# A change to a kernel

A Trainium2 kernel in raw Bass. Each change is traced through the code before it is run; then its result is given, and at the end why.

## The inputs

From the reference program:

~~~python
D_MODEL = 1024
BATCH = 1
SEQ = 256
DEPTH = 2
DEC_BATCH = 8
DEC_SEQ = 8
PAST_LEN = 1024
PAGE_SIZE = 128
H_A = 4
DK_A = 64
DV_A = 128
RET_CHUNK = 128
H_B = 4
DH_B = 64
DIL_PATTERNS = ((128, 1), (512, 4), (2048, 16))
WIN_MAX = 2048
H_C = 4
DQK_C = 32
DV_C = 64
H_X = 4
DH_X = D_MODEL // H_X
N_MEM = 256
D_FF = 2816
N_BUCKETS = 32
MAX_DISTANCE = 128
BLOCK = 128
ROPE_BASE = 10000.0
LN_EPS = 1e-5
RMS_EPS = 1e-6
NEG_INF = -1e30
DEEPNORM_ALPHA = (2 * DEPTH) ** 0.25
DEEPNORM_BETA = (8 * DEPTH) ** -0.25
IN_SPLITS = (H_A * DK_A, H_A * DK_A, H_A * DV_A, H_A * DV_A, H_B * DH_B, H_B * DH_B, H_B * DH_B, H_C * 2 * DQK_C, H_C * 2 * DQK_C, H_C * DV_C)
D_IN = sum(IN_SPLITS)
D_MIX = H_A * DV_A + H_B * DH_B + H_C * DV_C
kernel_name = "hybrid_ret_dilated_diff_step"
~~~

The reference program's inputs, by name, type and shape:

~~~text
x_prompt: float32 [1, 256, 1024]
x_sample: float32 [8, 8, 1024]
mem_prompt: float32 [1, 256, 1024]
cache_diff_k: float32 [80, 2, 128, 4, 64]
cache_diff_v: float32 [80, 2, 128, 4, 64]
cache_win_k: float32 [8, 2, 1024, 4, 64]
cache_win_v: float32 [8, 2, 1024, 4, 64]
state_ret: float32 [8, 2, 4, 64, 128]
cache_mem_k: float32 [8, 2, 256, 4, 256]
cache_mem_v: float32 [8, 2, 256, 4, 256]
page_table: int32 [8, 8]
w_in: float32 [2, 1024, 3072]
w_out: float32 [2, 1024, 1024]
diff_lambda: float32 [2, 4, 32]
diff_subln_g: float32 [2, 64]
rel_bias: float32 [32, 8]
w_xq: float32 [2, 1024, 1024]
w_xk: float32 [2, 1024, 1024]
w_xv: float32 [2, 1024, 1024]
w_xo: float32 [2, 1024, 1024]
ffn1_in: float32 [2, 1024, 5632]
ffn1_out: float32 [2, 2816, 1024]
ffn2_in: float32 [2, 1024, 5632]
ffn2_out: float32 [2, 2816, 1024]
ln_g: float32 [2, 4, 1024]
ln_b: float32 [2, 4, 1024]
~~~

## The kernel

This version passes the check below. Parts that the changes do not touch are left out, as marked.

~~~python
import math
from contextlib import ExitStack
import numpy as np
import concourse.bass as bass
from concourse import mybir
F32 = mybir.dt.float32
F32R = mybir.dt.float32r
I32 = mybir.dt.int32
ALU = mybir.AluOpType
ACT = mybir.ActivationFunctionType
AX = mybir.AxisListType
P = 128
D = 1024
KD = D // P
SEQ, DB, DT = 256, 8, 8
NS = DB * DT
T = SEQ + NS
L = 2
PAST, PAGE = 1024, 128
NPG = PAST // PAGE
# ... lines 21 to 28 left out
ALPHA = (2 * L) ** 0.25
# ... lines 30 to 32 left out
XSCALE = 256.0 ** -0.5
# ... lines 34 to 39 left out
H_FM, H_TM, H_OUT, H_MK, H_MV, H_XQ, H_XO = 0, 8, 24, 32, 40, 48, 56
assert SLOTS % RING == 0
MIXER = [(k, i) for k in ("diff_dec", "win_dec", "win_pro", "diff_pro") for i in range(4)]
CROSS = [(k, i) for k in ("cross_dec", "cross_pro") for i in range(4)]
ITEMS = MIXER + CROSS
# ... lines 45 to 50 left out
class Signal:
    def __init__(self, sem, per_layer, first=0):
        self.sem, self.per_layer, self.first = sem, per_layer, first
    def upto(self, layer, n):
        return layer * self.per_layer + (self.first + n)
def view(ap, dims):
    ap = ap[:]
    return bass.AP(ap.tensor, ap.offset, [list(ap.ap[0])] + [list(d) for d in dims])
def build(nc, a, o):
    ctx = ExitStack()
    with ctx:
# ... lines 62 to 65 left out
        def signal(name, per_layer, first=0):
            return Signal(sem(name), per_layer, first)
        ring = sb("ring", [P, RING, 2048])
        cache_at = nc.sbuf_base
        cache = sb("cache", [P, 4, 2048])
        xT_at = nc.sbuf_base
        x_pad = sb("xT", [P, KD * T + 64])
        yT = sb("yT", [P, KD, T])
        tok_at = nc.sbuf_base
        tok = sb("tok", [P, 3, 1024])
        xT = x_pad[:, 0:KD * T].rearrange("p (k t) -> p k t", k=KD)
# ... lines 77 to 102 left out
        heads_w = sb("heads_w", [64, 256])
        token_d = sb("token_d", [P, 4, NS])
        token_w = sb("token_w", [64, 4, NS])
        gate = sb("gate", [P, 2, T])
        params = sb("params", [P, L, 130])
        cur = sb("cur", [P, 130])
        subg = sb("subg", [P, L, 64])
        curg = sb("curg", [P, 64])
# ... lines 111 to 113 left out
        mean_var = sb("mean_var", [P, 3, 2])
        lnst = sb("lnst", [P, 3, 3])
        pt = sb("pt", [1, DB * NPG], I32)
        ps = ctx.enter_context(nc.psum_tensor("ps", [P, 8, 512], F32))
# ... lines 118 to 123 left out
        x_high, x_low = (t[:, 0:KD * T].rearrange("p (k t) -> p k t", k=KD) for t in (xh_pad, xl_pad))
# ... lines 125 to 136 left out
        tflat = tok[:, :, :].rearrange("p a b -> p (a b)")
        rp = [tflat[:, 768 * i:768 * (i + 1)].rearrange("p (g h d) -> p g h d", g=3, h=8) for i in range(4)]
        ytok = tflat[:, 0:2304].rearrange("p (g c) -> p g c", g=3)
        qc = tflat[:, 0:2048].rearrange("p (c b r) -> p c b r", c=KD, b=DB)
        prob = [arena[:, 0:1088], arena[:, 1088:2176]]
        pT = [arena[:, 2176:3328], arena[:, 3328:4480]]
        kd = arena[:, 0:512].rearrange("p (g h d) -> p g h d", g=2, h=HX)
        qTp = arena[:, 512:1024].rearrange("p (c t) -> p c t", c=2)
        kTp = arena[:, 1024:1536].rearrange("p (c t) -> p c t", c=2)
        qTs = arena[0:64, 1536:1792].rearrange("p (h t) -> p h t", h=HX)
        kTs = arena[0:64, 1792:2048].rearrange("p (h t) -> p h t", h=HX)
# ... lines 148 to 173 left out
        v_ready = [signal(f"v_ready{i}", 16 * (4 * NPG + 8)) for i in range(2)]
# ... lines 175 to 183 left out
        cur_done = signal("cur_done", 1)
# ... lines 185 to 189 left out
        lo_x = signal("lo_x", 16)
# ... lines 191 to 198 left out
        res_done = signal("res_done", 32)
        tok_psum = signal("tok_psum", 8)
# ... lines 201 to 208 stand in the diff
        fm_psum = signal("fm_psum", 4)
        fm_done = signal("fm_done", 8)
# ... lines 211 to 216 left out
        e_done = signal("e_done", NI)
        p_done = signal("p_done", NI)
        t_psum = signal("t_psum", NB)
        t_done = signal("t_done", NB)
        o_psum = signal("o_psum", NI)
        o_done = signal("o_done", NI)
        rt_psum = signal("rt_psum", 4)
        rt_act = signal("rt_act", 2)
        rt_dve = signal("rt_dve", 2)
        k_decayed = signal("k_decayed", 1)
# ... lines 227 to 246 left out
        qx_psum = signal("qx_psum", 4)
# ... lines 248 to 253 left out
        def banks(b, r0, r1, n):
            return view(ps[r0:r1, b, 0:1], [[1, n]])
        def layer_of(ap, l):
            return ap[bass.ds(l, 1)].rearrange("a p c -> (a p) c")
        def half_done(eng, l, q):
# ... lines 259 to 261 left out
            for s, first, before in ((out_psum, H_XO, 4), (qx_psum, H_XQ, 0), (mv_psum, H_MV, 0), (mk_psum, H_MK, 0),
                                     (out_psum, H_OUT, 0), (tm_psum, H_TM, 0), (fm_psum, H_FM, 0)):
                if q >= first:
                    eng.wait_ge(s.sem, s.upto(l, before + (q - first) // 2 + 1))
                    return
        passed = {e: sem(f"passed_{e}") for e in ("sp", "pe", "dve")}
        def wait_apart(eng, name, awaited, value):
            eng.wait_ge(awaited, value)
            eng.sem_inc(passed[name], 1)
# ... lines 271 to 279 left out
        def _(sp):
            for dst, name in BIAS:
                sp.dma_start(dst, a[name]).then_inc(bias_in, 16)
            sp.dma_start(xT[:], a["x"]).then_inc(x_in, 16)
            for dst, name, n in ((lamv, "diff_lambda", L * 128), (subg, "diff_subln_g", L * 64)):
                sp.dma_start(view(dst, [[1, n]]), bass.AP(a[name].tensor, 0, [[0, P], [1, n]])).then_inc(small_in, 16)
# ... lines 286 to 290 left out
            sp.dma_start(hank[:, :, :], bass.AP(a["brow"].tensor, OFF - 255, [[1, P], [NU, NH], [1, 256]])).then_inc(hank_in, 16)
# ... lines 292 to 297 left out
            with sp.Fori(0, L) as l:
# ... lines 299 to 304 left out
                def pages(numbers, what, ready, slot0):
                    for b2 in range(2):
                        for pg in range(NPG):
                            src = a[what][bass.ds(numbers[b2][pg], 1), bass.ds(l, 1)].rearrange("a b p c -> (a b p) c")
                            sp.dma_start(cache[:, slot0 + b2, 256 * pg:256 * pg + 256], src).then_inc(ready[b2].sem, 16)
                def diff_keys(numbers, before):
                    if before:
                        wait_apart(sp, "sp", s_psum.sem, s_psum.upto(l, before))
                    pages(numbers, "dk", k_ready, 0)
                def diff_values(numbers, before):
                    if before:
                        wait_apart(sp, "sp", o_psum.sem, o_psum.upto(l, before))
                    pages(numbers, "dv", v_ready, 2)
                def pair(name, used, before, g, ready, slot0, n):
                    sp.wait_ge(used.sem, used.upto(l, before) + g)
                    for b2 in range(2):
                        src = a[name][bass.ds(l, 1), bass.ds(g * 2 + b2, 1)].rearrange("a b p c -> (a b p) c")
                        sp.dma_start(cache[:, slot0 + b2, 0:n], src).then_inc(ready[b2].sem, 16)
                def win_keys(g):
                    pair("wk", s_psum, 4, g, k_ready, 0, 2 * WK)
                def win_values(g):
                    pair("wv", o_psum, 4, g, v_ready, 2, 2 * WK)
                def cross_keys(g, before):
                    pair("ck", s_psum, before, g, k_ready, 0, 2048)
                def cross_values(g, before):
                    pair("cv", o_psum, before, g, v_ready, 2, 2048)
                def outputs_of_projections():
                    sp.wait_ge(fm_done.sem, fm_done.upto(l, 8))
                    sp.wait_ge(tm_dve.sem, tm_dve.upto(l, 9))
                    sp.dma_start(o["fm"][bass.ds(l, 1)].rearrange("a p c t -> (a p) c t"),
                                 view(fm[:, 2, 0:1], [[4 * T, 2], [1, 2 * T]])).then_inc(out_prj.sem, 16)
                    sp.dma_start(o["tm"][bass.ds(l, 1)].rearrange("a p g c -> (a p) g c"),
                                 view(tmat(0, P, 0, 1536, 1), [[2048, 3], [1, 512]])).then_inc(out_prj.sem, 16)
# ... lines 338 to 341 left out
                for g in range(1, 4):
                    numbers.append(page_numbers(g))
                    diff_keys(numbers[g], g)
                    if g == 1:
                        outputs_of_projections()
                        sp.dma_start(view(s_dec, [[1, 2048]]), layer_of(a["state"], l)).then_inc(st_in.sem, 16)
# ... lines 348 to 351 left out
                with sp.Fori(1, 4) as g:
                    win_keys(g)
                    win_values(g - 1)
                cross_keys(0, 8)
                win_values(3)
                cross_values(0, 8)
                wait_apart(sp, "sp", st_act.sem, st_act.upto(l, 1))
                sp.dma_start(layer_of(o["s_pro"], l), view(s_pro, [[1, 512]])).then_inc(out_st.sem, 16)
                sp.wait_ge(st_dve.sem, st_dve.upto(l, 4))
                sp.dma_start(layer_of(o["s_dec"], l), view(s_dec, [[1, 2048]])).then_inc(out_st.sem, 16)
                sp.wait_ge(y_done.sem, y_done.upto(l, 1))
                sp.wait_ge(out_prj.sem, out_prj.upto(l, 32))
                sp.dma_start(memT, a["memT"]).then_inc(mem_in.sem, 16)
                cross_keys(1, len(MIXER))
                with sp.Fori(2, 4) as g:
                    cross_keys(g, len(MIXER))
                    cross_values(g - 1, len(MIXER))
                cross_values(3, len(MIXER))
                sp.wait_ge(mk_act.sem, mk_act.upto(l, 8))
                sp.dma_start(layer_of(o["mk"], l), view(mkT, [[1, 2048]])).then_inc(out_mem.sem, 16)
                sp.wait_ge(mv_dve.sem, mv_dve.upto(l, 4))
                sp.dma_start(layer_of(o["mv"], l), view(mvt, [[1, 2048]])).then_inc(out_mem.sem, 16)
            sp.wait_ge(x_act.sem, x_act.upto(L - 1, 16))
            sp.wait_ge(x_dve.sem, x_dve.upto(L - 1, 16))
            sp.dma_start(o["x"], xT[:]).then_inc(out_x, 16)
# ... lines 377 to 381 left out
        def _(pool):
# ... lines 383 to 401 left out
        def _(pe):
# ... lines 403 to 419 left out
            mm(ps[:, 2, 0:DT], sel_d, hank_d[:, 1024:1032], start=True, stop=True).then_inc(set_pe, 1)
# ... lines 421 to 424 left out
            mm(ps[0:64, 2, 0:DT], sel_w, hank_w[:, 1024:1032], start=True, stop=True).then_inc(set_pe, 1)
            pe.wait_ge(set_dve, 5)
            with pe.Fori(0, L) as l:
# ... lines 428 to 434 left out
                def ffn_in(u):
                    wait_apart(pe, "pe", lo_x.sem, lo_x.upto(l, 12 * u + 4))
# ... lines 437 to 473 left out
                def half_slot(q):
# ... lines 475 to 486 stand in the diff
                        yield m
                def blocks(q0, high, low, step, groups, banks_of, free, even):
                    for n, bank0 in enumerate(banks_of):
                        for j in range(4):
                            wh, wl = half_slot(q0 + 4 * n + j)
                            if j == 0:
                                free(n)
                            for i in range(2):
                                c = slice(512 * i, 512 * i + 512)
                                for g in range(groups):
                                    at = (2 * j + i) * step + P * g
                                    xh, xl = high[:, at:at + P], low[:, at:at + P]
                                    out, first, end = ps[:, bank0 + g, :], j == 0 and i == 0, j == 3 and i == 1
                                    mm(out, xh, wh[:, c], start=first, stop=False)
                                    mm(out, xh, wl[:, c], start=False, stop=False)
                                    last = mm(out, xl, wh[:, c], start=False, stop=end)
                            last.then_inc((w_used if j % 2 else even).sem, 1)
                def project(u, q0):
                    def free(m):
                        if m >= 2:
                            pe.wait_ge(res_done.sem, res_done.upto(l, 8 * u + m - 1))
                    for m in chunks(q0, x_high, x_low, T, free, out_psum):
                        if m:
# ... lines 510 to 518 stand in the diff
                        for g in range(3):
                            w = min(P, T - P * g)
                            last = tr(ps[:, m % 2, P * g:P * g + w], tok[0:w, g, P * m:P * m + P])
                        last.then_inc(xt_psum.sem, 1)
                def projections():
# ... lines 524 to 530 stand in the diff
                            pe.wait_ge(tm_dve.sem, tm_dve.upto(l, 3 * (n - 1)))
                    blocks(H_TM, xh_pad, xl_pad, T, 3, (2, 5, 2, 5), block_read, tm_psum)
                def memory():
                    pe.wait_ge(lo_mem.sem, lo_mem.upto(l, 2))
                    def free(m):
                        if m >= 2:
                            pe.wait_ge(mk_act.sem, mk_act.upto(l, m - 1))
                    for _ in chunks(H_MK, mem_high, mem_low, 256, free, mk_psum):
# ... lines 539 to 545 left out
                def cache_in(ready, s, b2):
                    r = ready[b2]
                    pe.wait_ge(r.sem, r.upto(l, 16 * (NPG * min(s + 1, 4) + max(s - 3, 0))))
                def scores(i, first):
# ... lines 550 to 573 left out
                    elif kind in ("win_pro", "diff_pro"):
                        maps = 1 if kind == "win_pro" else 2
                        for m in range(maps):
                            r, w = 64 * (n % 2) + 32 * m, 64 // maps
                            q0, k0 = (0, 2) if kind == "win_pro" else (4, 6)
# ... lines 579 to 594 left out
                def transposes(i, first):
# ... lines 596 to 598 left out
                    for b in range(BATCHES[i]):
# ... lines 600 to 614 left out
                        elif kind == "cross_pro":
                            for qb in range(2):
                                for kb in range(2):
                                    last = tr(ps[:, 6, 256 * kb + P * qb:256 * kb + P * qb + P],
                                              p[:, 256 * qb + P * kb:256 * qb + P * kb + P])
# ... lines 620 to 622 left out
                        last.then_inc(t_psum.sem, 1)
                def values(i, first):
                    kind, n = ITEMS[i]
                    t = pT[i % 2]
                    pe.wait_ge(t_done.sem, t_done.upto(l, BEFORE[i] + BATCHES[i]))
                    if i > first:
                        pe.wait_ge(o_done.sem, o_done.upto(l, i))
                    if kind in ("diff_dec", "win_dec"):
                        nk, w, v0 = (8, 64, 256) if kind == "diff_dec" else (6, 32, 0)
                        for b2 in range(2):
                            cache_in(v_ready, n if kind == "diff_dec" else 4 + n, b2)
                            for k in range(nk + 1):
# ... lines 635 to 637 left out
                                else:
                                    lhs, rhs = t[:, at:at + w], cache[:, 2 + b2, 256 * k:256 * k + 256]
# ... lines 640 to 645 left out
                    elif kind == "diff_pro":
                        v = [tmat(0, P, kb, 1792 + 64 * n, 64) for kb in range(2)]
                        mm(ps[:, 7, 0:64], t[:, 0:128], v[0], start=True, stop=True)
                        mm(ps[:, 7, 64:128], t[:, 128:256], v[0], start=True, stop=False)
                        last = mm(ps[:, 7, 64:128], t[:, 256:384], v[1], start=False, stop=True)
                    elif kind == "cross_dec":
                        for c in range(KD):
                            for b2 in range(2):
                                if c == 0:
                                    cache_in(v_ready, 8 + n, b2)
                                for kb in range(2):
                                    q = 64 * kb + 32 * b2 + DT * (c // 2)
                                    last = mm(ps[:, 7, 16 * c + DT * b2:16 * c + DT * b2 + DT],
                                              cache[:, 2 + b2, 1024 * kb + P * c:1024 * kb + P * c + P],
                                              t[:, q:q + DT], start=(kb == 0), stop=(kb == 1))
                    else:
                        for cc in range(2):
                            for kb in range(2):
                                last = mm(ps[:, 7, 256 * cc:256 * cc + 256],
                                          mvt[:, kb, 256 * n + P * cc:256 * n + P * cc + P],
                                          t[:, 256 * kb:256 * kb + 256], start=(kb == 0), stop=(kb == 1))
                    last.then_inc(o_psum.sem, 1)
                def attention(first, end):
                    scores(first, first)
                    for i in range(first, end):
                        if i + 1 < end:
                            scores(i + 1, first)
                        transposes(i, first)
                        values(i, first)
                def retention():
                    pe.wait_ge(o_done.sem, o_done.upto(l, len(MIXER)))
                    for b, at in ((0, 0), (1, 256)):
                        for c in range(2):
# ... lines 679 to 750 left out
                        last.then_inc(y_psum.sem, 1)
                    pe.wait_ge(y_low.sem, y_low.upto(l, 7))
# ... lines 753 to 759 stand in the diff
                pe.wait_ge(tm_dve.sem, tm_dve.upto(l, 9))
                pe.wait_ge(q_built.sem, q_built.upto(l, 1))
                attention(0, len(MIXER))
                retention()
# ... lines 764 to 774 stand in the diff
                pe.wait_ge(o_done.sem, o_done.upto(l, NI))
# ... lines 776 to 781 left out
        def _(act):
            fn = nc.scalar.activation
            act.sem_inc(x_act.sem, 1)
            act.wait_ge(x_in, 16)
            fn(x_high, xT, ACT.Copy).then_inc(hi_x.sem, 4)
            act.wait_ge(set_dve, 2)
            fn(small[:, 4:8], small[:, 0:4], ACT.Exp).then_inc(set_act, 1)
            with act.Fori(0, L) as l:
                def high_weights(f, s, add=0):
# ... lines 791 to 796 left out
                    fn(w_high[:, pos % 2, 0:n], ring[:, pos % RING, 0:n], ACT.Copy).then_inc(hi_w.sem, 1)
                high_weights(0, 0)
                high_weights(0, 1)
                act.wait_ge(cur_done.sem, cur_done.upto(l, 1))
                def ffn_gate(u):
                    def chunk(j, i):
                        act.wait_ge(a_psum.sem, a_psum.upto(l, NF * u + j + 1) + i)
                        fn(gate[:, j % 2, :], ps[:, 2 * (j % 2), 0:T], ACT.Silu).then_inc(silu_done.sem, 1)
# ... lines 805 to 814 left out
                def high_x(u, pair):
# ... lines 816 to 821 stand in the diff
                    if q % 2 == 0:
                        r = w_ready[pos % RING]
                        act.wait_ge(r.sem, r.upto(l, 16 * (pos // RING + 1)))
                    if q in (H_FM, H_FM + 1):
# ... lines 826 to 830 left out
                    fn(m_high[place][:, q % 2, :], ring[:, pos % RING, 1024 * (q % 2):1024 * (q % 2) + 1024], ACT.Copy)\
                        .then_inc(hi_m.sem, 1)
                def norm(u, fill=None, before=()):
                    for q in before:
                        high_half(q)
                    if u == 2:
                        high_weights(1, 0)
                        high_weights(1, 1)
# ... lines 839 to 846 stand in the diff
                        act.wait_ge(xt_psum.sem, xt_psum.upto(l, 8 * u + m + 1))
                        fn(xT[:, m, :], ps[:, 0, 0:T], ACT.Identity, bias=cur[:, 64 + 8 * u + m:65 + 8 * u + m], scale=cur[:, 8 * u + m:8 * u + m + 1]
                           ).then_inc(x_act.sem, 1)
                        if m:
                            high_x(u, m // 2 - 1)
                    high_x(u, 3)
                def memory():
                    for m in range(KD):
# ... lines 855 to 857 left out
                        fn(mkT[:, m, :], ps[:, m % 2, 0:256], ACT.Copy).then_inc(mk_act.sem, 1)
                    for q in range(H_MV + 2, H_XQ + 2):
                        high_half(q)
                def exponentials(i):
# ... lines 862 to 868 left out
                    for j, (r0, r1, at, w) in enumerate(parts):
                        cross = kind[:5] == "cross"
                        src = banks(b0, r0, r1, 512)[:, at:at + w] if cross else p[r0:r1, at:at + w]
                        last = fn(p[r0:r1, at:at + w], src, ACT.Exp, bias=st[r0:r1, 4 + j:5 + j],
                                  scale=XSCALE if cross else 1.0, accum_out=st[r0:r1, 8 + j:9 + j])
# ... lines 874 to 897 left out
                for m in range(8):
                    high_half(H_FM + m + 2)
                    half_done(act, l, H_FM + m)
                    scale = {0: 64 ** -0.5, 2: 32 ** -0.5}.get(m // 2, 1.0)
                    fn(fm[:, m, :], ps[:, m % 2, 0:T], ACT.Copy, scale=scale).then_inc(fm_done.sem, 1)
# ... lines 903 to 905 left out
                for g in range(3):
                    w = min(P, T - P * g)
                    fn(tmat(0, w, g, 1024, 512), ps[0:w, 2 + g, :], ACT.Silu).then_inc(tm_act.sem, 1)
                attention(0, len(MIXER))
                for b, dst, scale in ((0, qTp, 1.0), (1, kTp, 0.125)):
                    act.wait_ge(rt_psum.sem, rt_psum.upto(l, b + 1))
                    fn(view(dst, [[1, 512]]), ps[:, b, :], ACT.Copy, scale=scale).then_inc(rt_act.sem, 1)
# ... lines 913 to 920 left out
                fn(view(s_pro, [[1, 512]]), ps[0:64, 0, :], ACT.Copy).then_inc(st_act.sem, 1)
# ... lines 922 to 924 left out
                fn(small[:, 24:48], small[:, 0:24], ACT.Sqrt).then_inc(rsd_done.sem, 1)
                act.wait_ge(out_st.sem, out_st.upto(l, 32))
                act.wait_ge(y_done.sem, y_done.upto(l, 1))
                for i, c in enumerate((0, 1, 2, 3, 6, 7)):
                    act.wait_ge(y_psum.sem, y_psum.upto(l, i + 1))
                    fn(x_high[:, c, :], ps[:, i % 2, 0:T], ACT.Copy).then_inc(y_high.sem, 1)
                fn(x_high[:, 4:6, :], xT[:, 4:6, :], ACT.Copy).then_inc(y_high.sem, 1)
# ... lines 932 to 934 left out
                for i in range(2):
                    fn(mem_high[:, 4 * i:4 * i + 4, :], memT[:, 4 * i:4 * i + 4, :], ACT.Copy).then_inc(hi_mem.sem, 1)
# ... lines 937 to 939 left out
                for m in range(KD):
# ... lines 941 to 944 left out
                    fn(qc[:, m, :, DT * (m // 2):DT * (m // 2) + DT],
                       ps[:, m % 2, SEQ:T].rearrange("p (b t) -> p b t", b=DB), ACT.Copy).then_inc(qx_act.sem, 1)
# ... lines 947 to 951 left out
        def _(dve):
            V = nc.vector
            dve.sem_inc(x_dve.sem, 1)
# ... lines 955 to 970 left out
            V.tensor_tensor(brow, banks(0, 0, NH, NU), counts, ALU.add).then_inc(set_dve, 1)
# ... lines 972 to 979 left out
            V.tensor_copy(view(bias_pro[:, 0, 0:1], [[1, 2048]]), banks(3, 0, P, 2048)).then_inc(set_dve, 1)
            dve.wait_ge(set_pe, 3)
            V.tensor_copy(bias_dd[:], banks(0, 0, P, PAST))
            V.tensor_tensor(view(bias_dn[:, 0, 0:1], [[DT, 32], [1, DT]]), view(ps[:, 2, 0:1], [[0, 32], [1, DT]]),
                            view(mask_d[:, 0, 0:1], [[1, 32], [0, DT]]), ALU.add).then_inc(set_dve, 1)
# ... lines 985 to 987 left out
            V.tensor_tensor(view(bias_wn[:, 0, 0:1], [[DT, 32], [1, DT]]), view(ps[0:64, 2, 0:1], [[0, 32], [1, DT]]),
                            view(mask_w[:, 0, 0:1], [[1, 32], [0, DT]]), ALU.add).then_inc(set_dve, 1)
            dve.wait_ge(set_act, 1)
            for i in range(L):
                own_step(V.tensor_tensor(params[:, i, 128:129], small[:, 5 + 2 * i:6 + 2 * i], small[:, 4 + 2 * i:5 + 2 * i],
                                         ALU.subtract))
                own_step(V.tensor_tensor(params[:, i, 128:129], params[:, i, 128:129], lconst[:, i:i + 1], ALU.subtract))
                V.scalar_tensor_tensor(params[:, i, 129:130], lconst[:, 5:6], params[:, i, 128:129], lconst[:, 4:5],
                                       ALU.mult, ALU.add)
                own_step(V.tensor_scalar(subg[:, i, :], subg[:, i, :], lconst[:, 2 + i:3 + i], None, ALU.mult))
            dve.wait_ge(const_in, 16 * len(CONSTS))
            with dve.Fori(0, L) as l:
                step = [0]
                def link(ins, alone=False):
                    step[0] += 1
                    ins.then_inc(dve_step.sem, 1)
                    if alone:
                        wait_apart(dve, "dve", dve_step.sem, dve_step.upto(l, step[0]))
                    else:
                        dve.wait_ge(dve_step.sem, dve_step.upto(l, step[0]))
                V.tensor_copy(cur[:], params[:, bass.ds(l, 1), :].rearrange("p a c -> p (a c)"))
                V.tensor_copy(curg[:], subg[:, bass.ds(l, 1), :].rearrange("p a c -> p (a c)")).then_inc(cur_done.sem, 1)
                wait_apart(dve, "dve", cur_done.sem, cur_done.upto(l, 1))
                neglam, sign = cur[:, 128:129], cur[:, 129:130]
                def low_weights(f, s, add=0):
                    pos = (POS_FFN1, POS_FFN2)[f] + s
                    n = 2048 if s < NF else 11 * P
                    dve.wait_ge(hi_w.sem, hi_w.upto(l, FFN_SLOTS * f + s + 1) + add)
                    V.tensor_tensor(w_low[:, pos % 2, 0:n], ring[:, pos % RING, 0:n],
                                    w_high[:, pos % 2, 0:n].bitcast(F32), ALU.subtract).then_inc(lo_w.sem, 1)
                def low_half(q):
                    pos, place = POS_MIX + q // 2, int(q >= H_XO)
                    dve.wait_ge(hi_m.sem, hi_m.upto(l, q + 1))
                    V.tensor_tensor(m_low[place][:, q % 2, :], ring[:, pos % RING, 1024 * (q % 2):1024 * (q % 2) + 1024],
                                    m_high[place][:, q % 2, :].bitcast(F32), ALU.subtract).then_inc(lo_m.sem, 1)
                def low_x(u, pair):
                    dve.wait_ge(hi_x.sem, hi_x.upto(l, 4 * u + pair + 1))
                    c = slice(2 * pair, 2 * pair + 2)
                    V.tensor_tensor(x_low[:, c, :], xT[:, c, :], x_high[:, c, :].bitcast(F32), ALU.subtract)\
                        .then_inc(lo_x.sem, 1)
                def ffn_gate(u, pos0):
                    def chunk(j, i):
# ... lines 1030 to 1032 left out
                        V.tensor_tensor(h, h, ps[:, 2 * (j % 2) + 1:2 * (j % 2) + 2, 0:T], ALU.mult).then_inc(prod_done.sem, 1)
# ... lines 1034 to 1051 left out
                def norm(u, scale, ready, fill=None, after=None):
                    for m in range(KD):
                        ready(m)
                        V.scalar_tensor_tensor(yT[:, m, :], ps[:, m % 2, 0:T], scale, yT[:, m, :], ALU.mult, ALU.add)\
                            .then_inc(res_done.sem, 1)
                        if after:
                            after(m)
                        if m == 6:
                            dve.wait_ge(tok_psum.sem, tok_psum.upto(l, 2 * u + 1))
                            statistics(0)
                    dve.wait_ge(tok_psum.sem, tok_psum.upto(l, 2 * u + 2))
                    link(statistics(1), alone=True)
                    for g in range(3):
                        w = min(P, T - P * g)
                        last = V.bn_aggr(mean_var[0:w, g, :], bn[0:w, g, :, :].rearrange("p a b -> p (a b)"))
                    link(last)
                    V.tensor_scalar(lnst[:, :, 0], mean_var[:, :, 1], LN_EPS, None, ALU.add).then_inc(var_done.sem, 1)
                    dve.wait_ge(sd_done.sem, sd_done.upto(l, u + 1))
# ... lines 1070 to 1096 stand in the diff
                            low_weights(f, NF + 2 * m + 2)
                        dve.wait_ge(w_used.sem, w_used.upto(l, (POS_FFN1, POS_FFN2)[f] + NF + 2 * m + 2))
                    def after(m):
                        if m < KD - 1:
                            low_weights(f, NF + 2 * m + 3)
                    return ready, after
                def square_out(q0):
                    return lambda m: half_done(dve, l, q0 + m)
# ... lines 1105 to 1133 left out
                def maxima(i):
# ... lines 1135 to 1157 left out
                    else:
# ... lines 1159 to 1161 left out
                        V.tensor_scalar(st[0:r1, 4:4 + k], st[0:r1, 0:k], -XSCALE, None, ALU.mult).then_inc(m_done.sem, 1)
# ... lines 1163 to 1184 left out
                def outputs(i):
                    kind, n = ITEMS[i]
                    dve.wait_ge(o_psum.sem, o_psum.upto(l, i + 1))
                    if kind == "diff_dec":
                        last = V.tensor_tensor(own_d[n], ps[:, 7, 0:256], heads_d[:], ALU.mult)
                    elif kind == "win_dec":
                        last = V.tensor_tensor(own_w[n], ps[0:64, 7, 0:256], heads_w[:], ALU.mult)
                    elif kind == "win_pro":
                        r = 64 * (n % 2)
                        last = V.tensor_copy(xT[r:r + 64, 4 + n // 2, 0:256], ps[r:r + 64, 7, 0:256])
                    elif kind == "diff_pro":
                        last = V.tensor_copy(ytok[:, 0:2, 512 + 64 * n:576 + 64 * n],
                                             ps[:, 7, 0:128].rearrange("p (g e) -> p g e", g=2))
                    else:
                        if kind == "cross_dec":
                            c, t, w = slice(0, KD), slice(SEQ + 16 * n, SEQ + 16 * n + 16), 128
                        else:
                            c, t, w = slice(2 * n, 2 * n + 2), slice(0, SEQ), 512
                        out = ps[:, 7, 0:w].rearrange("p (c t) -> p c t", c=c.stop - c.start)
                        link(V.tensor_copy(x_high[:, c, t], out))
                        last = V.tensor_tensor(x_low[:, c, t], out, x_high[:, c, t].bitcast(F32), ALU.subtract)
                    last.then_inc(o_done.sem, 1)
                def attention(first, end):
                    maxima(first)
                    normalise(first)
                    for i in range(first, end):
                        if i + 1 < end:
                            maxima(i + 1)
                        elif end == NI:
                            low_half(H_XO)
                            low_half(H_XO + 1)
                        outputs(i)
                        if i + 1 < end:
                            normalise(i + 1)
                def retention():
                    dve.wait_ge(out_prj.sem, out_prj.upto(l, 32))
                    for g in range(2):
                        V.tensor_tensor(kd[:, g, :, :], view(tmat(0, P, g, 256, 1), [[64, HX], [1, 64]]),
                                        view(kdec[:, g, 0:1], [[1, HX], [0, 64]]), ALU.mult)
                    V.tensor_tensor(kx[:, :, :, :], view(tmat(0, NS, 2, 256, 1), [[64, HX], [0, DB], [1, 64]]),
                                    view(kmask[:, 0, 0:1], [[DB, HX], [1, DB], [0, 64]]), ALU.mult).then_inc(k_decayed.sem, 1)
                    dve.wait_ge(rt_psum.sem, rt_psum.upto(l, 3))
                    V.tensor_copy(view(qTs, [[1, 256]]), ps[0:64, 2, 0:256])
                    V.tensor_tensor(qx[:, :, :, :], view(ps[:, 2, 0:1], [[64, HX], [0, 4], [1, NS]]), qdec[:], ALU.mult)\
                        .then_inc(rt_dve.sem, 1)
                    dve.wait_ge(rt_psum.sem, rt_psum.upto(l, 4))
                    V.tensor_scalar(view(kTs, [[1, 256]]), ps[0:64, 3, 0:256], 0.125, None, ALU.mult).then_inc(rt_dve.sem, 1)
# ... lines 1232 to 1278 left out
                def between_out(m):
                    low_half(H_OUT + m + 2)
                    if m in (4, 5):
                        i = m - 4
                        dve.wait_ge(hi_mem.sem, hi_mem.upto(l, i + 1))
                        V.tensor_tensor(mem_low[:, 4 * i:4 * i + 4, :], memT[:, 4 * i:4 * i + 4, :],
                                        mem_high[:, 4 * i:4 * i + 4, :].bitcast(F32), ALU.subtract).then_inc(lo_mem.sem, 1)
                def memory():
                    for q in range(H_MK + 2, H_MV + 6):
                        low_half(q)
                    for n in range(2):
# ... lines 1290 to 1292 left out
                        if n == 0:
                            for q in range(H_MV + 6, H_XQ + 2):
                                low_half(q)
                def between_xo(m):
                    if m < 6:
                        low_half(H_XO + m + 2)
                    else:
                        low_weights(1, m - 6)
                for pair in range(4):
                    low_x(-1, pair)
                low_weights(0, 0)
# ... lines 1304 to 1310 stand in the diff
                for j in range(4):
                    low_half(H_TM + j + 2)
                spread_queries()
                for n in range(3):
                    for g in range(3):
# ... lines 1316 to 1319 left out
                        if H_TM + 4 * n + 6 + g < H_OUT:
                            low_half(H_TM + 4 * n + 6 + g)
# ... lines 1322 to 1329 left out
                V.memset(view(tok[:, 0, 0:1], [[1, 2048]]), 0.0).then_inc(qc_zero.sem, 1)
# ... lines 1331 to 1336 left out
                ready, after = ffn_out(1)
                norm(3, 0.5, ready, after=after)
                assert step[0] == DVE_STEPS, step[0]
def constants():
# ... lines 1341 to 1363 left out
    for kind, rows, maps in (("d", 64, 2), ("w", 32, 1)):
        r = np.arange(2 * rows)
        head, b2 = r % rows // (DT * maps), r // rows
# ... lines 1367 to 1384 left out
    pair = np.arange(4)
# ... lines 1386 to 1405 left out
def kernel(**inputs):
# ... lines 1407 to 1464 left out
    bk, ck, bv, cv = fm[0], fm[1], tm[:, :, 0:256], tm[:, :, 256:512]
# ... lines 1466 to 1476 left out
~~~

## The check

Each version is built for the chip and then run in the instruction-level simulator with its race detector on. The run must end, and the outputs must be finite and agree with the reference within bounds. A version can fail by a data race, a semaphore race, a deadlock, NaN or inf, wrong values, a read of memory that it has not written, or a refusal by the build. The simulator fills memory that was never written with NaN and refuses most reads of bytes that still belong to an earlier tile.

## Change 1, to the kernel above

~~~diff
--- before.py
+++ after.py
@@ -201,8 +201,8 @@
         var_done = signal("var_done", 4)
         sd_done = signal("sd_done", 4)
         par_done = signal("par_done", 4)
-        norm_dve = signal("norm_dve", 4)
-        norm_act = signal("norm_act", 4)
+        norm_dve = signal("norm_dve", 8)
+        norm_act = signal("norm_act", 8)
         xt_psum = signal("xt_psum", 32)
         x_act = signal("x_act", 16, 1)
         x_dve = signal("x_dve", 16, 1)
@@ -475,12 +475,17 @@
                     pe.wait_ge(lo_m.sem, lo_m.upto(l, q + 1))
                     place = int(q >= H_XO)
                     return m_high[place][:, q % 2, :], m_low[place][:, q % 2, :]
-                def chunks(q0, high, low, n, free, even):
+                def chunks(q0, high, low, n, free, even, x_at=None):
                     for m in range(KD):
                         wh, wl = half_slot(q0 + m)
                         free(m)
+                        if m < 2 and x_at is not None:
+                            x = x_dve if m else x_act
+                            pe.wait_ge(x.sem, x.upto(l, x_at))
                         for k in range(KD):
                             c = slice(k * P, (k + 1) * P)
+                            if m == 0 and k % 2 == 0 and x_at is not None:
+                                pe.wait_ge(lo_x.sem, lo_x.upto(l, x_at + k // 2 + 1))
                             last = three(ps[:, m % 2, 0:n], wh[:, c], wl[:, c], high[:, k, :], low[:, k, :],
                                          k == 0, k == KD - 1)
                         last.then_inc((w_used if m % 2 else even).sem, 1)
@@ -510,9 +515,10 @@
                             back_to_tokens(u, m - 1)
                     back_to_tokens(u, KD - 1)
                 def back_to_features(u):
-                    pe.wait_ge(norm_dve.sem, norm_dve.upto(l, u + 1))
-                    pe.wait_ge(norm_act.sem, norm_act.upto(l, u + 1))
                     for m in range(KD):
+                        if m % 4 == 0:
+                            pe.wait_ge(norm_dve.sem, norm_dve.upto(l, 2 * u + m // 4 + 1))
+                            pe.wait_ge(norm_act.sem, norm_act.upto(l, 2 * u + m // 4 + 1))
                         if m >= 2:
                             x = x_dve if m % 2 else x_act
                             pe.wait_ge(x.sem, x.upto(l, 4 * u + m // 2))
@@ -524,7 +530,7 @@
                     def free(m):
                         if m >= 2:
                             pe.wait_ge(fm_done.sem, fm_done.upto(l, m - 1))
-                    for _ in chunks(H_FM, x_high, x_low, T, free, fm_psum):
+                    for _ in chunks(H_FM, x_high, x_low, T, free, fm_psum, 4):
                         pass
                     def block_read(n):
                         if n >= 2:
@@ -753,7 +759,6 @@
                 ffn_in(0)
                 project_ffn(0, 0)
                 back_to_features(0)
-                pe.wait_ge(lo_x.sem, lo_x.upto(l, 8))
                 projections()
                 pe.wait_ge(fm_done.sem, fm_done.upto(l, 8))
                 pe.wait_ge(tm_act.sem, tm_act.upto(l, 3))
@@ -764,11 +769,10 @@
                 project(1, H_OUT)
                 memory()
                 back_to_features(1)
-                pe.wait_ge(lo_x.sem, lo_x.upto(l, 12))
                 def free(m):
                     if m >= 2:
                         pe.wait_ge(qx_act.sem, qx_act.upto(l, m - 1))
-                for _ in chunks(H_XQ, x_high, x_low, T, free, qx_psum):
+                for _ in chunks(H_XQ, x_high, x_low, T, free, qx_psum, 8):
                     pass
                 pe.wait_ge(qx_act.sem, qx_act.upto(l, 8))
                 attention(len(MIXER), NI)
@@ -816,6 +820,7 @@
                     act.wait_ge(x_act.sem, x_act.upto(l, 4 * u + pair + 1))
                     act.wait_ge(x_dve.sem, x_dve.upto(l, 4 * u + pair + 1))
                     c = slice(2 * pair, 2 * pair + 2)
+                    fn(yT[:, c, :], xT[:, c, :], ACT.Copy, scale=ALPHA)
                     fn(x_high[:, c, :], xT[:, c, :], ACT.Copy).then_inc(hi_x.sem, 1)
                 def high_half(q):
                     pos, place = POS_MIX + q // 2, int(q >= H_XO)
@@ -839,8 +844,9 @@
                     act.wait_ge(var_done.sem, var_done.upto(l, u + 1))
                     fn(lnst[:, :, 1], lnst[:, :, 0], ACT.Sqrt).then_inc(sd_done.sem, 1)
                     act.wait_ge(par_done.sem, par_done.upto(l, u + 1))
-                    fn(tok[:, 1, :], banks(4, 0, P, 1024), ACT.Identity, bias=lnst[:, 1, 2:3],
-                       scale=lnst[:, 1, 1:2]).then_inc(norm_act.sem, 1)
+                    for i in range(2):
+                        fn(tok[:, 1, 512 * i:512 * i + 512], ps[:, 4 + i, :], ACT.Identity, bias=lnst[:, 1, 2:3],
+                           scale=lnst[:, 1, 1:2]).then_inc(norm_act.sem, 1)
                     if fill:
                         fill()
                     for m in range(0, KD, 2):
@@ -1070,27 +1076,22 @@
                     link(V.reciprocal(lnst[:, :, 1], lnst[:, :, 1]))
                     V.scalar_tensor_tensor(lnst[:, :, 2], mean_var[:, :, 0], -1.0, lnst[:, :, 1], ALU.mult, ALU.mult)\
                         .then_inc(par_done.sem, 1)
-                    for g in (0, 2):
-                        w = min(P, T - P * g)
-                        last = V.tensor_scalar(tok[0:w, g, :], banks(2 + 2 * g, 0, w, 1024), mean_var[0:w, g, 0:1],
-                                               lnst[0:w, g, 1:2], ALU.subtract, ALU.mult)
-                    last.then_inc(norm_dve.sem, 1)
+                    for i in range(2):
+                        for g in (0, 2):
+                            w = min(P, T - P * g)
+                            last = V.tensor_scalar(tok[0:w, g, 512 * i:512 * i + 512], ps[0:w, 2 + 2 * g + i, :],
+                                                   mean_var[0:w, g, 0:1], lnst[0:w, g, 1:2], ALU.subtract, ALU.mult)
+                        last.then_inc(norm_dve.sem, 1)
                     if fill:
                         fill()
                     for m in range(1, KD, 2):
                         dve.wait_ge(xt_psum.sem, xt_psum.upto(l, 8 * u + m + 1))
                         V.tensor_scalar(xT[:, m, :], ps[:, 1, 0:T], cur[:, 8 * u + m:8 * u + m + 1],
                                         cur[:, 64 + 8 * u + m:65 + 8 * u + m], ALU.mult, ALU.add).then_inc(x_dve.sem, 1)
-                        if m > 1:
-                            residual(u, m // 2 - 1)
-                    residual(u, 3)
-                def residual(u, pair):
-                    dve.wait_ge(x_dve.sem, x_dve.upto(l, 4 * u + pair + 1))
-                    dve.wait_ge(x_act.sem, x_act.upto(l, 4 * u + pair + 1))
-                    c = slice(2 * pair, 2 * pair + 2)
-                    V.tensor_scalar(yT[:, c, :], xT[:, c, :], ALPHA, None, ALU.mult)
+                        if m > 1 and u < 3:
+                            low_x(u, m // 2 - 1)
                     if u < 3:
-                        low_x(u, pair)
+                        low_x(u, 3)
                 def ffn_out(f):
                     def ready(m):
                         if m < KD - 1:
@@ -1304,7 +1305,8 @@
                 low_weights(0, 1)
                 ffn_gate(0, POS_FFN1)
                 ready, after = ffn_out(0)
-                norm(0, 0.5, ready, lambda: (low_half(H_FM), low_half(H_FM + 1)), after)
+                norm(0, 0.5, ready, lambda: low_half(H_FM), after)
+                low_half(H_FM + 1)
                 V.memset(tmat(64, P, 2, 0, 2048), 0.0)
                 for q in range(H_FM + 2, H_TM + 2):
                     low_half(q)
~~~

### Trace

1. The hunks, in order.
   - `norm_dve` and `norm_act` go from 4 to 8 counts per layer.
   - `chunks` gains `x_at`, with PE waits on `x_act`/`x_dve` for m<2 and on `lo_x` inside m=0.
   - `back_to_features` waits for the norm at m=0 and m=4.
   - `projections` passes 4, the query chunks pass 8, and the two whole `lo_x` waits (8 and 12) go.
   - ACT `high_x` also writes `yT` from `xT`, scaled by ALPHA.
   - The ACT norm writes `tok[:, 1]` in two 512-column halves from banks 4 and 5.
   - The DVE norm does the same for groups 0 and 2 (banks 2, 3, 6, 7).
   - `residual` disappears with its waits on `x_dve` and `x_act`; `low_x` is called directly, only for u<3.
   - `low_half(H_FM + 1)` moves from norm 0's fill to after norm 0.

2. Do the half-norm counts match? For u=0, halves i=0 and i=1 raise each semaphore to 8l+1 and 8l+2; for u=3 to 8l+7 and 8l+8. PE waits `2 * u + m // 4 + 1`: u=0, m=0 gives 1, m=4 gives 2; u=3, m=4 gives 8. Transposes m=0..3 read `tok` columns 0..511, all in half 0; m=4..7 read 512..1023. The old `banks(2 + 2 * g, 0, w, 1024)` covered banks 2,3 and 6,7; `2 + 2 * g + i` gives 2,6 then 3,7. The shapes are [w,512] on both sides. PE meanwhile writes banks 0 and 1, so no bank is shared with the reads of 3, 5 and 7. Closed.

3. Could an older wait on these semaphores now be too weak? `memory()` on PE comes before `back_to_features(1)`, and its lines 539 to 545 are left out. The DVE `memory` calls `low_half` from `H_MK + 2` on; if it runs as norm 1's fill, as its place suggests, it follows both halves on DVE, and PE's `half_slot` waits for `lo_m`. ACT's `mk_act` increments likewise stand behind `norm_act` in that arrangement. The call lines are left out, so this rests on that order; nothing printed contradicts it.

4. The `chunks` waits. In `projections`, x_at=4: m=0 waits `x_act.upto(l, 4)` = 16l+5, the fourth ACT feature write of norm 0, so the last read of bank 0 is over. m=1 waits `x_dve` likewise for bank 1. At k=0,2,4,6 `lo_x` is awaited at 5, 6, 7, 8; `low_x(-1, …)` gives 1..4 and `low_x(0, …)` gives 5..8. `low_x` waits for `hi_x`, so `x_high` is covered too. For x_at=8 the numbers are 9..12, those of norm 1. Later chunks m and the `H_TM` blocks follow the last of these waits on PE. The removed whole waits are replaced. Closed.

5. Can the moved `low_half(H_FM + 1)` deadlock? PE needs `lo_m` 2 only at m=1 of the projection. DVE reaches that half after norm 0, whose last need is `xt_psum` 8 and `hi_x` pair 3; PE has issued all eight transposes by then. The order of `lo_m` increments remains 1, 2, 3. No cycle.

6. `yT` now comes from ACT. Before the write: DVE's in-place residual update and PE's transposes of `yT` precede `xt_psum`, which ACT awaits. After it: the `x_high` activation behind it raises `hi_x`; the Trainium skill's PSUM page states that ScalarE's queue is strict FIFO. For u<3, `low_x(u, 3)` waits `hi_x` before the next norm reads `yT`. For u=3, `low_x(-1, pair)` in the next layer waits it: layer 0's last increment gives 4+16=20, and `upto(1, 0)` must be that count if the initial 4 is the signal's offset (its line is left out, but the passing code needs it). Closed. Copy with a scale on SBUF operands is legal on ScalarE.

7. `low_x` without the `x_act`/`x_dve` waits: it reads even chunks from ACT and odd chunks from DVE. `high_x` waits both before raising `hi_x`, which `low_x` awaits. Closed for u<3.

8. What went with `residual` for u=3? The old `residual(3, 3)` made DVE execute `dve.wait_ge(x_act.sem, x_act.upto(l, 4 * u + pair + 1))`, count 16 of the layer: every ACT feature write of norm 3 done. The new code, for u=3, has `if m > 1 and u < 3` and `if u < 3`, so no `low_x` and no wait on ACT. After the m=7 `tensor_scalar`, DVE has only `assert step[0] == DVE_STEPS`, which emits nothing, then the next trip.

9. What does DVE write first in the next trip? `V.tensor_copy(cur[:], params[:, bass.ds(l, 1), :]...)`, with no wait before it. Who still reads `cur`? ACT in norm 3: `bias=cur[:, 64 + 8 * u + m:...]`, `scale=cur[:, 8 * u + m:...]`, columns 94 and 30 for m=6. Is that read ordered before the copy by another path? DVE's m=7 step waits `xt_psum.upto(0, 32)`, from PE's m=7 transposes. PE at m=7 waits `x_dve.upto(0, 15)`, DVE's m=5; PE at m=6 waits `x_act.upto(0, 15)`, ACT's m=4. So ACT's m=0, 2, 4 are ordered, while nothing PE has awaited covers ACT's m=6.

10. Could ACT's `cur_done` wait or the loop edge close it? `cur_done` orders the DVE write before ACT's later reads, the opposite direction. `dve.Fori` and `act.Fori` are separate loops on separate engines, and the cumulative `upto(layer, n)` counts carry all cross-engine order. The Trainium skill's overview says that engines run in parallel and synchronise only through semaphores. The later `hi_x` wait of `low_x(-1, 0)` comes after the copy, and covers pair 0 first in any case. The suspicion stands: in layer 1 DVE overwrites `cur` while ACT's m=6 activation of layer 0 may still read it.

11. Weighing. Counts, banks, operands and `yT` ordering hold. The removed `x_act` wait in norm 3 was the only printed order between ACT's last read of `cur` and its rewrite. This is a write-after-read on SBUF with no ordering on any schedule, so the race detector should report it at the turn from layer 0 to layer 1. Wrong scales for chunk 6 would be only a possible consequence. The forecast is a data race.

Verdict before the run: it fails with a data race (chance of passing: 6 in 100).

### Result

The version failed with a data race.

~~~text
RaceCondition: Single-core race (core 0)
WRITE(cur) without proper synchronization with prior op READ(cur) which is Activation instruction #382, but this WRITE is only synchronized with Activation instructions through #379.
Prior Instruction I-7508 : ACT Activation wait:S[xt_psum]>=R[Activation_tmp_7243] out=[dt.float32@xT_set+1920:[[2624, 128], [1, 320]]] in=[dt.float32@ps_set:[[4096, 128], [1, 320]], dt.float32@cur_set+94:[[130, 128], [1, 1]], dt.float32@cur_set+30:[[130, 128], [1, 1]], 0] func=ActivationFunctionType.Identity  update:S[x_act]++1
Current Instruction I-7572 : DVE TensorCopy out=[dt.float32@cur_set:[[130, 128], [1, 130]]] in=[dt.float32@params_set:R[DVE_tmp_7577][[260, 128], [1, 130]]] 
~~~

## Trying a fix

Steps 8 to 10 found it: the TensorCopy into `cur`, I-7572, is ordered only through ACT #379, while #382, I-7508, reads columns 94 and 30, chunk 6 of norm 3. DVE must again await `x_act` 16 there; a static-operand instruction can carry it.

~~~diff
--- before.py
+++ after.py
@@ -1087,4 +1087,6 @@
                     for m in range(1, KD, 2):
                         dve.wait_ge(xt_psum.sem, xt_psum.upto(l, 8 * u + m + 1))
+                        if u == 3 and m == KD - 1:
+                            dve.wait_ge(x_act.sem, x_act.upto(l, 16))
                         V.tensor_scalar(xT[:, m, :], ps[:, 1, 0:T], cur[:, 8 * u + m:8 * u + m + 1],
                                         cur[:, 64 + 8 * u + m:65 + 8 * u + m], ALU.mult, ALU.add).then_inc(x_dve.sem, 1)
~~~

Count 16 of `x_act` comes from ACT's m=6 activation, so the next trip's copy into `cur` follows it. That activation needs only `xt_psum` 31 and earlier DVE chunks, never DVE's m=7, so no cycle arises. `yT` and `lnst` are ordered by `hi_x` before their next use. What remains is a second race hidden behind the first, perhaps in left-out lines; a pass is likely. Chance of passing: 88 in 100.

The patched version failed with a data race.

~~~text
RaceCondition: Single-core race (core 0)
WRITE(cur) without proper synchronization with prior op READ(cur) which is DVE instruction #748, but this WRITE is only synchronized with DVE instructions through #747.
Prior Instruction I-9443 : DVE TensorScalarPtr wait:S[x_act]>=R[DVE_tmp_9440] out=[dt.float32@xT_set+2240:[[2624, 128], [1, 320]]] in=[dt.float32@ps_set+512:[[4096, 128], [1, 320]], dt.float32@cur_set+31:[[130, 128], [1, 1]], dt.float32@cur_set+95:[[130, 128], [1, 1]]] op0=AluOpType.mult reverse0=False op1=AluOpType.add reverse1=False apply_transpose=False is_tensor_scalar_addr=False is_scalar_tensor_tensor=False is_tensor_tensor_scan=False negate_second_output=False  update:S[x_dve]++1
Current Instruction I-7572 : DVE TensorCopy out=[dt.float32@cur_set:[[130, 128], [1, 130]]] in=[dt.float32@params_set:R[DVE_tmp_7577][[260, 128], [1, 130]]] 
~~~

### A second try, on top of the first

The first fault is gone: the ACT read of `cur` is no longer named. The first patch fell short, because the deleted `residual(3, 3)` had held two waits, and only `x_act` came back. The new message names I-9443, DVE's own m=7 TensorScalarPtr of norm 3, which reads `cur` columns 31 and 95. The next trip's copy into `cur`, I-7572, is ordered only through DVE #747, while that read is #748. Queue order alone does not complete a read before a later write on this engine. Formerly `dve.wait_ge(x_dve.sem, ...)` at pair 3 awaited count 16. The repair tried here supplies that wait after m=7's `tensor_scalar`, which raises the count, and before the copy. The `else` branch beside `low_x(u, 3)` touches only norm 3; norms 0 to 2 do not precede a rewrite of `cur`.

~~~diff
--- before.py
+++ after.py
@@ -1095,4 +1095,6 @@
                     if u < 3:
                         low_x(u, 3)
+                    else:
+                        dve.wait_ge(x_dve.sem, x_dve.upto(l, 16))
                 def ffn_out(f):
                     def ready(m):
~~~

The eight odd chunks' increments end at count 16 with m=7 of norm 3, and DVE issues that increment before the wait, so the wait is reachable and covers read #748. The earlier `x_act` wait keeps the ACT read ordered. The new risk is a wait that stands last in the loop body with no instruction behind it; standing waits directly before a loop already pass. Another hidden race is possible but unlikely. Chance of passing: 90 in 100.

The patched version passed the check.

The pass confirms that both readers of `cur` are now ordered before the copy; no run tests the second hunk alone, and the patched version was not run on a chip. It is a cure. Placed before m=7, the `x_act` wait gives up the overlap of that step with ACT's m=6. Both waits could instead stand before the copy. "The eight odd chunks' increments" is false: each norm has four, sixteen per layer. "Queue order alone does not complete a read before a later write on this engine" is shown only as a rule of the check; whether a chip's DVE could overwrite `cur` before its own earlier read is not shown here.

## Why change 1 failed

The deciding rule is in the messages, and the Trainium skill's architecture overview states it for two engines: they run in parallel, ordered only by semaphores, and unsynchronised access to the same memory is a real hazard. A chip could scale chunk 6 with layer 1's parameters; not run.

Before the change, the last call of `residual` protected the copy against both readers, ACT and DVE itself. The second fault has its own rule: the check counts an earlier read by DVE itself as finished only where a wait or an explicit drain covers it, the wait being on the read's own increment or on that of a later compute instruction of DVE, directly or through another engine's waits. The older place in the queue does not count, as the second message shows. One wait on the other engine therefore left half of the lost order missing.

The trace in hindsight. The forecast was right. Steps 8 to 10 decided it, by listing which wait vanished with `residual` for u=3 and then asking what the next trip's first DVE write overwrites. But step 9 asked who still reads `cur` and named ACT alone. DVE's own m=7 step reads it too, and the vanished `x_dve` wait had covered that read. The second message showed this.

Step 3 rests on the left-out place where `memory` is called, and step 6 on the left-out declaration of `hi_x`. The first result settles that nothing unseen, such as the loop edge doubted in step 10, orders ACT's m=6 read before the copy. The pass of the patched version, which keeps the half-norm counts and the `yT` move, shows that they hold in this check together, though no run tested either alone.

To carry over. When a change removes a helper that contained waits, list all of them, those on the waiting engine's own semaphore included, and check its last loop trip too: find what the waiting engine overwrites next, including at the top of the next layer, and whether another wait covers the final read of that buffer by each engine, its own reads among them.
